# A change to a kernel

A Trainium2 kernel in raw Bass. Each change is traced through the code before it is run; then its result is given, and at the end why.

## The inputs

From the reference program:

~~~python
D_MODEL = 1024
BATCH = 1
SEQ = 1024
DEPTH = 2
DEC_BATCH = 8
DEC_SEQ = 1
PAST_LEN = 8192
PAGE_SIZE = 128
N_MIXERS = 2
N_S5_LAYERS = (DEPTH + 1) // 2
N_CONV_LAYERS = DEPTH // 2
S5_WIDTH = D_MODEL
S5_GROUP_CH = 16
S5_GROUPS = S5_WIDTH // S5_GROUP_CH
S5_STATE = 64
D_CONV = D_MODEL
CONV_W = 3
D_FF = 2816
ALPHA = (2.0 * DEPTH) ** 0.25
BETA = (8.0 * DEPTH) ** -0.25
LN_EPS = 1e-5
kernel_name = "hybrid_s5_shortconv_convffn_decode_step"
~~~

The reference program's inputs, by name, type and shape:

~~~text
x_prompt: float32 [1, 1024, 1024]
x_sample: float32 [8, 1, 1024]
c_prompt: float32 [1, 1024]
c_sample: float32 [8, 1024]
state_s5_re: float32 [1, 8, 64, 64]
state_s5_im: float32 [1, 8, 64, 64]
state_conv: float32 [1, 8, 2, 1024]
state_ffn: float32 [2, 8, 2, 5632]
w_ada: float32 [1024, 12288]
b_ada: float32 [12288]
s5_w_in: float32 [1, 1024, 1024]
s5_lam_re: float32 [1, 64, 64]
s5_lam_im: float32 [1, 64, 64]
s5_log_dt: float32 [1, 64]
s5_b_re: float32 [1, 64, 64, 16]
s5_b_im: float32 [1, 64, 64, 16]
s5_c_re: float32 [1, 64, 16, 64]
s5_c_im: float32 [1, 64, 16, 64]
s5_d: float32 [1, 1024]
s5_w_glu: float32 [1, 1024, 2048]
sc_w_in: float32 [1, 1024, 3072]
sc_conv_w: float32 [1, 3, 1024]
sc_w_out: float32 [1, 1024, 1024]
ffn_w_up: float32 [2, 1024, 5632]
ffn_conv_w: float32 [2, 3, 5632]
ffn_conv_b: float32 [2, 5632]
ffn_w_down: float32 [2, 2816, 1024]
ln_g: float32 [2, 2, 1024]
ln_b: float32 [2, 2, 1024]
~~~

## The kernel

This version passes the check below. Parts that the changes do not touch are left out, as marked.

~~~python
import math
from contextlib import ExitStack
import numpy as np
import concourse.bass as bass
from concourse import mybir
F32 = mybir.dt.float32
F32R = mybir.dt.float32r
I32 = mybir.dt.int32
ALU = mybir.AluOpType
ACT = mybir.ActivationFunctionType
D = 1024
KC = 8
SEQ = 1024
NS = 8
NT = SEQ + NS
TH = NT // 3
PT2 = SEQ - 2 * TH
DFF = 2816
FC = DFF // 128
G = 64
GC = 16
P = 64
NP_ = G // 2
L = 8
NCH = SEQ // L
ALPHA = 4.0 ** 0.25
EPS = 1e-5
ADA0 = 16
NADA = 96 - ADA0
U_S5, U_GLU, U_UP, U_SC = 8, 16, 4, 6
NU = U_S5 + U_GLU + 2 * (FC * 2 + FC) + 8 * 3 + 8
UP_GLU = U_S5
UP_F0 = UP_GLU + U_GLU
UP_SC = UP_F0 + 2 * FC
UP_F1 = UP_SC + 24
N_GLU = U_S5
N_F0 = N_GLU + U_GLU
N_SC = N_F0 + 3 * FC
# ... lines 39 to 42 left out
PK_WT, PK_CA, PK_BD, PK_CD, PK_ROT = 0, 1024, 2176, 2432, 2688
PK = PK_ROT + 1024
KPH = 9
def bc(ap, shape):
    return ap.to_broadcast(shape)
def trunk_kernel(nc, xT, cT, wada, bada, wstream, lam, bT, cS, dT, h0T, ident, eye16, pmask, lnp,
                 cwf, cwc, stf, stc, yT, sfin, ssm, fb, fs1, cb, cs1):
    ctx = ExitStack()
    with ctx:
        def sem(name):
            return ctx.enter_context(nc.semaphore(name))
        def sb(name, shape, dt=F32, stack=ctx):
            return stack.enter_context(nc.sbuf_tensor(name, shape, dt))
        pack_dram = nc.dram_tensor("s5_pack", (KC, 128, PK), F32, kind="Internal").ap()
        k0_dram = nc.dram_tensor("s5_k0", (KC, 128, 128), F32, kind="Internal").ap()
        HH = sb("HH", [128, KC, NT], F32R)
        HL = sb("HL", [128, KC, NT], F32R)
        RAW = sb("RAW", [128, 2, 1024])
        ew = ExitStack()
        AW = sb("AW", [128, 8, 1024], F32, ew)
        ew.close()
        WH = sb("WH", [128, 4, 1024], F32R)
        WL = sb("WL", [128, 4, 1024], F32R)
        ADA = sb("ADA", [128, 2, 1024])
        MOD = sb("MOD", [128, 96, 9])
        BADA = sb("BADA", [128, 96])
        SC = sb("SC", [128, KC, 9])
        IDN = sb("IDN", [128, 128])
        ONES = sb("ONES", [128, 128])
        ZERO = sb("ZERO", [128, 1])
        EPST = sb("EPST", [128, 1])
        LNP = sb("LNP", [128, 4, 2, KC])
        LC = sb("LC", [128, 4, KC])
        CWC = sb("CWC", [128, KC, 3])
        STC = sb("STC", [128, KC, 2, NS])
        CB = sb("CB", [128, KC, 10])
        early = ExitStack()
        UALL = sb("UALL", [128, KC, NT], F32, early)
        AP_ = sb("AP_", [128, 2, NP_, KPH], F32, early)
        RHO = sb("RHO", [128, NP_], F32, early)
        H0 = sb("H0", [128, 2, NP_, NS], F32, early)
        SSM = H0
        SFIN = sb("SFIN", [128, 2, NP_], F32, early)
        DSK = sb("DSK", [128, KC], F32, early)
        E16 = sb("E16", [128, GC], F32, early)
        PM = sb("PM", [128, 4, NS], F32, early)
        ea = ExitStack()
        PKA = sb("PKA", [128, PK], F32, ea)
        LAM = sb("LAM", [128, 3, NP_], F32, ea)
        BR = sb("BR", [128, 2, NP_, GC], F32, ea)
        CR = sb("CR", [128, 2, NP_, GC], F32, ea)
        BB = sb("BB", [128, 2, NP_, GC], F32, ea)
        AR = sb("AR", [128, 2, NP_, L], F32, ea)
        UP7 = sb("UP7", [128, 2, 7, NP_], F32, ea)
        Q = sb("Q", [128, 24, NP_], F32, ea)
        QI = sb("QI", [128, NP_], I32, ea)
        BD = sb("BD", [128, 2, 4, 2, GC], F32, ea)
        KR = sb("KR", [128, 128], F32, ea)
        TP = sb("TP", [128, 2, 4 * KPH * GC], F32, ea)
        RP = sb("RP", [128, 256], F32, ea)
        XSB = sb("XSB", [128, SEQ], F32, ea)
        XTB = sb("XTB", [128, SEQ], F32, ea)
        XS = sb("XS", [128, KC, NS], F32, ea)
        HS = sb("HS", [128, KC, NS], F32, ea)
        XIN = [UALL[:, 6, 0:SEQ], XSB[:, :]] + [UALL[:, k, 0:SEQ] for k in range(KC - 2)]
        XT = [UALL[:, 7, 0:SEQ], XTB[:, :]]
        FIRST = [UALL[:, 0:2, 0:1024], UALL[:, 2:4, 0:1024], UALL[:, 4:6, 0:1024], ADA[:, :, :],
                 PKA[:, 0:2048].rearrange("p (a n) -> p a n", a=2), AW[:, 4:6], AW[:, 6:8], AW[:, 2:4]]
        EV = [t[0:9, 512 * i:512 * (i + 1)] for t in (BB[:, :, :, :].rearrange("p a b c -> p (a b c)"),
                                                      TP[:, :, :].rearrange("p a b -> p (a b)")) for i in range(2)]
        RT = [Q[:, 8 * i:8 * (i + 1), :].rearrange("p a b -> p (a b)") for i in range(3)] + [RP[:, :]]
# ... lines 114 to 116 left out
        PKB = sb("PKB", [128, PK], F32, eb)
        UF = sb("UF", [128, L, NCH], F32, eb)
        UTOK = sb("UTOK", [128, 8, L, GC], F32, eb)
        UT = sb("UT", [128, 8, NCH], F32, eb)
        TQ = sb("TQ", [128, 4, 4, NCH], F32, eb)
        GS = sb("GS", [128, 2, 4, NCH + 1], F32, eb)
        TT = sb("TT", [128, 8, 128], F32, eb)
        UM = sb("UM", [128, 4, NS], F32, eb)
        SQ_ = sb("SQ_", [128, 8, 4 * NS], F32, eb)
        YT = UTOK[:, :, :, :].rearrange("p a b c -> p (a b c)").rearrange("p (s n) -> p s n", s=L)
        eb.close()
        early.close()
        X = sb("X", [128, KC, NT])
        eh = ExitStack()
        HBUF = sb("HBUF", [128, 2, KC, TH], F32, eh)
        HB = [HBUF[:, 0], HBUF[:, 1]]
        eh.close()
        GH = sb("GH", [128, 4, NT], F32R)
        GL = sb("GL", [128, 4, NT], F32R)
        ROWS = sb("ROWS", [128, 4, NT + 2])
        CWF = sb("CWF", [128, FC, 2, 4])
        STF = sb("STF", [128, FC * 2, 2, NS])
        FB = sb("FB", [128, FC * 2, 10])
        FSA = sb("FSA", [128, KC, NS])
        SMP = sb("SMP", [128, 2, KC, NS])
# ... lines 142 to 144 left out
        LSQ = rows_flat[:, 0:KC * TH].rearrange("p (k t) -> p k t", k=KC)
        LT = rows_flat[:, KC * TH:KC * TH + 4 * TH].rearrange("p (k t) -> p k t", k=4)
        BK = [ctx.enter_context(nc.psum_tensor(f"bank{i}", [128, 512], F32)) for i in range(8)]
# ... lines 148 to 167 left out
        s_dev = sem("down_bank_taken")
        s_h = sem("h_ready")
        s_ones = sem("masks_ready")
        s_pw = sem("power_tables_ready")
# ... lines 172 to 207 left out
        s_late = sem("late_constants_loaded")
        s_row = sem("rows_used")
        s_conv = sem("gate_conv_ready")
        s_gelu = sem("gelu_ready")
        s_prod = sem("product_ready")
        s_ghi = sem("product_hi_written")
        s_g2 = sem("hidden_chunk_ready")
        s_xr = sem("residual_ready")
        s_mean = sem("mean_done")
        s_cent = sem("centered")
        s_sq = sem("squares_ready")
        s_var = sem("variance_done")
        s_sd = sem("deviation_ready")
        s_xn = sem("normalized")
        s_hh = sem("h_half_modulated")
        s_xup = sem("alpha_x_ready")
        s_y2 = sem("output_chunk_ready")
        s_st = sem("state_loaded")
        s_out = sem("outputs_stored")
        s_fout = sem("ffn_state_stored")
        N_CST, N_CST2 = 3, 12
        block = ctx.enter_context(nc.Block())
        @block.sync
        def _(sp):
            sp.dma_start(SC[:, :, :], cT).then_inc(s_c, 16)
            for i in range(8):
                sp.dma_start(FIRST[i], wada[2 * i:2 * i + 2, :, :].rearrange("a p n -> p a n")).then_inc(s_first[i], 16)
                if i == 3:
                    for dst, src in ((BADA[:, :], bada), (IDN[:, :], ident), (LAM[:, :, :], lam)):
                        sp.dma_start(dst, src).then_inc(s_cst, 16)
            for k in range(2):
# ... lines 239 to 242 left out
            for dst, src in ((XS[:, :, :], xT[:, :, SEQ:NT]), (LNP[:, :, :, :], lnp),
# ... lines 244 to 246 left out
                sp.dma_start(dst, src).then_inc(s_cst2, 16)
            def load_unit(n, slot):
                sp.wait_ge(s_unit, n - 1)
                sp.dma_start(RAW[:, slot, :], wstream[bass.ds(n, 1), :, :].rearrange("a p n -> p (a n)"))\
                    .then_inc(s_raw[slot], 16)
            def load_ada(u, slot):
                sp.wait_ge(s_ada, u - 1)
                sp.dma_start(ADA[:, slot, :], wada[bass.ds(ADA0 + u, 1), :, :].rearrange("a p n -> p (a n)"))\
                    .then_inc(s_adain[slot], 16)
# ... lines 256 to 258 left out
            for u in range(2):
                sp.dma_start(ADA[:, u, :], wada[ADA0 + u, :, :]).then_inc(s_adain[u], 16)
            load_unit(2, 0)
            load_unit(3, 1)
            with sp.Fori(0, KC // 2) as a:
                for q in range(2):
                    j = 2 * a + q
                    load_unit(j + 4, q)
                    load_ada(j + 2, q)
                    sp.wait_ge(s_kr, j + 1)
                    sp.dma_start(k0_dram[bass.ds(j, 1), :, :].rearrange("a p n -> p (a n)"), KR[:, :]).then_inc(s_krd, 16)
# ... lines 270 to 281 left out
            def load_pack(j, at, n, s):
                sp.dma_start(PKB[:, at:at + n],
                             pack_dram[bass.ds(j, 1), :, at:at + n].rearrange("a p n -> p (a n)")).then_inc(s, 16)
            def s5_loads(j, first):
                if not first:
                    sp.wait_ge(s_e, j)
                load_pack(j, PK_WT, 1024, s_wtl)
                if not first:
                    sp.wait_ge(s_bu, j)
                load_pack(j, PK_BD, 256, s_wtl)
                if not first:
                    sp.wait_ge(s_tu, j)
                kd = k0_dram[bass.ds(j, 1), :, :].rearrange("a (g c) n -> c (a g) n", c=GC)
                for s in range(L):
                    sp.dma_start(TT[GC * s:GC * (s + 1), :, GC * s:128], kd[:, :, 0:128 - GC * s]).then_inc(s_tl, 16)
                if not first:
                    sp.wait_ge(s_g, j)
                load_pack(j, PK_ROT, 1024, s_rl)
                if not first:
                    sp.wait_ge(s_y, j)
                load_pack(j, PK_CA, 1152, s_cal)
                load_pack(j, PK_CD, 256, s_cal)
            s5_loads(0, True)
            with sp.Fori(1, KC) as j:
                s5_loads(j, False)
            sp.wait_ge(s_hl, KC)
            sp.dma_start(sfin, SFIN[:, :, :]).then_inc(s_out, 16)
            sp.dma_start(ssm, SSM[:, :, :, :]).then_inc(s_out, 16)
            sp.wait_ge(s_out, 32)
            sp.dma_start(X[:, :, :], xT).then_inc(s_xl, 16)
            sp.dma_start(CWF[:, :, :, :], cwf[0]).then_inc(s_late, 16)
            sp.dma_start(STF[:, :, :, :], stf[0]).then_inc(s_late, 16)
            with sp.Fori(0, 4) as a:
                for b in range(4):
                    load_unit(12 + 4 * a + b, b % 2)
                    load_ada(10 + 4 * a + b, b % 2)
            with sp.Fori(0, 10) as a:
                for b in range(6):
                    load_unit(28 + 6 * a + b, b % 2)
                    if b < 4:
                        load_ada(26 + 4 * a + b, b % 2)
            with sp.Fori(0, 7) as a:
                for b in range(2):
                    load_unit(88 + 2 * a + b, b)
                    load_ada(66 + 2 * a + b, b)
            with sp.Fori(51, NU // 2) as a:
                for b in range(2):
                    load_unit(2 * a + b, b)
            sp.wait_ge(s_y2, 1)
            sp.dma_start(cb, CB[:, :, :]).then_inc(s_out, 16)
            sp.dma_start(cs1, STC[:, :, 1, :]).then_inc(s_out, 16)
            sp.dma_start(fb[1], FB[:, :, :]).then_inc(s_out, 16)
            sp.dma_start(fs1[1], STF[:, :, 1, :]).then_inc(s_out, 16)
            for t in range(3):
                sp.wait_ge(s_y2, KC * (t + 1))
                sp.dma_start(yT[:, :, TH * t:TH * (t + 1)], X[:, :, TH * t:TH * (t + 1)]).then_inc(s_out, 16)
            sp.wait_ge(s_out, 16 * 9)
        @block.gpsimd
        def _(pool):
            pool.memset(ZERO[:, :], 0.0)
            pool.memset(EPST[:, :], EPS)
            pool.memset(ONES[:, :], 1.0 / D).then_inc(s_ones, 1)
            pool.drain()
            pool.wait_ge(s_adaev, 1)
            def split_unit(n, slot):
                pool.wait_ge(s_raw[slot % 2], 8 * (n - slot % 2) + 16)
                pool.tensor_tensor(WH[:, slot, :], RAW[:, slot % 2, :], bc(ZERO[:, :], [128, 1024]), ALU.add).then_inc(s_hi, 1)
                pool.wait_ge(s_hi, n + 1)
                pool.tensor_tensor(WL[:, slot, :], RAW[:, slot % 2, :], WH[:, slot, :].bitcast(F32), ALU.subtract)\
                    .then_inc(s_unit, 1)
            R = PKA[:, PK_ROT:PK_ROT + 1024].rearrange("p (a b c) -> p a b c", a=2, b=4)
            pool.memset(R[:, 0, :, 0:1], 1.0)
            pool.memset(R[:, 1, :, 0:1], 0.0)
            pool.drain()
            def rotations(j, first):
                if not first:
                    pool.wait_ge(s_pkr, 16 * j)
                for lv in range(6):
# ... lines 360 to 365 left out
                    pool.tensor_tensor(t[3], R[:, 1, :, 0:m], ur, ALU.mult)
                    pool.drain()
                    pool.tensor_tensor(R[:, 0, :, m:2 * m], t[0], t[1], ALU.subtract)
                    last = pool.tensor_tensor(R[:, 1, :, m:2 * m], t[2], t[3], ALU.add)
                    if lv < 5:
                        pool.drain()
                last.then_inc(s_rtab, 1)
            for n in range(4):
# ... lines 374 to 386 left out
            pool.memset(GS[:, :, :, 0:1], 0.0).then_inc(s_ones, 1)
            with pool.Fori(0, 3) as a:
                for b in range(4):
                    pool.wait_ge(s_up, 3 * (4 * a + b) + 3 * 9)
# ... lines 391 to 395 left out
                    def ups_(k):
                        nonlocal u
                        for _ in range(k):
                            u += 1
                            seq.append((s_up, 3 * u))
# ... lines 401 to 411 left out
            used = users()
            assert len(used) == NU
            def straight(lo, hi):
                for n in range(lo, hi):
                    pool.wait_ge(*used[n - 4])
                    split_unit(n, n % 4)
            def looped(lo, count):
                with pool.Fori(0, count) as a:
                    for q in range(12):
                        s, v = used[lo + q - 4]
                        step = 24 if s is s_up else 48
                        assert used[lo + q - 4 + 12 * (count - 1)] == (s, v + step * (count - 1))
                        pool.wait_ge(s, v + step * a)
                        split_unit(lo + q + 12 * a, (lo + q) % 4)
            def residual(li):
                for t in range(3):
                    pool.wait_ge(s_h, 3 * li + t + 1)
                    for k in range(KC):
                        xk = X[:, k, TH * t:TH * (t + 1)]
                        m = pool.tensor_scalar(xk, xk, LC[:, 2, k:k + 1], LC[:, 3, k:k + 1], ALU.mult, ALU.add)
                m.then_inc(s_xup, 1)
            straight(N_F0, N_F0 + 4)
            residual(0)
            straight(N_F0 + 4, N_F0 + 12)
            looped(N_F0 + 12, 4)
            straight(N_F0 + 60, N_SC + 4)
            residual(1)
            straight(N_SC + 4, N_F1 + 4)
            residual(2)
            straight(N_F1 + 4, N_F1 + 12)
            looped(N_F1 + 12, 4)
            straight(N_F1 + 60, NU)
        @block.tensor
        def _(pe):
            def ada_block(o, slot, count):
                pe.wait_ge(s_adain[slot], 16 * count)
                for i in range(KC):
                    m = pe.matmul(o, ADA[:, slot, 128 * i:128 * (i + 1)], SC[:, i, :], start=i == 0, stop=i == KC - 1)
                m.then_inc(s_ada, 1)
            def up_unit(n, slot, u, wait_bank=True, ada=None):
                pe.wait_ge(s_unit, n + 1)
                par = slot % 2
                for t in range(3):
                    if wait_bank:
                        pe.wait_ge(s_ev, 3 * u + t - 5)
                    if t == 2 and ada is not None:
                        ada_block(BK[3 * par + 2][:, TH:TH + 9], par, ada)
                    o = BK[3 * par + t][:, 0:TH]
                    for k in range(KC):
                        wh = WH[:, slot, 128 * k:128 * (k + 1)]
                        wl = WL[:, slot, 128 * k:128 * (k + 1)]
                        hh, hl = HH[:, k, TH * t:TH * (t + 1)], HL[:, k, TH * t:TH * (t + 1)]
                        pe.matmul(o, wh, hh, start=k == 0, stop=False)
                        pe.matmul(o, wh, hl, start=False, stop=False)
# ... lines 466 to 511 left out
            def s5_inputs(j, first=False, second=False):
                pe.wait_ge(s_uf, j + 1)
                if not first and not second:
                    pe.wait_ge(s_hl, j - 1)
                for h in range(2):
# ... lines 517 to 526 left out
                pe.wait_ge(s_utev, 2 * j + 2)
                if not first:
                    pe.wait_ge(s_rot, j)
                for q in range(4):
# ... lines 531 to 536 left out
            def s5_toeplitz(j):
                pe.wait_ge(s_tl, 128 * (j + 1))
                for g2 in range(2):
                    for q in range(4):
                        m = pe.matmul(BK[2 + g2][:, 128 * q:128 * (q + 1)], UT[:, 2 * q + g2, :], TT[:, 2 * q + g2, :],
                                      start=q == 0, stop=False, skip_group_check=True)
                m.then_inc(s_tu, 1)
                pe.wait_ge(s_um, j + 1)
                for pl in range(2):
                    m = pe.matmul(BK[6][:, 32 * pl:32 * (pl + 1)], PKB[:, PK_BD + 128 * pl:PK_BD + 128 * (pl + 1)],
                                  UM[:, :, :].rearrange("p a b -> p (a b)"), start=True, stop=True)
                m.then_inc(s_bu, 1)
            def s5_outputs(j):
# ... lines 550 to 554 left out
                for g2 in range(2):
                    rows = slice(64 * g2, 64 * (g2 + 1))
                    for q in range(4):
                        for pl in range(2):
# ... lines 559 to 572 left out
            def scan_step(j, first):
                s5_inputs(j + 1, second=first)
                s5_outputs(j)
                s5_toeplitz(j + 1)
            scan_step(0, True)
            with pe.Fori(1, KC - 1) as j:
                scan_step(j, False)
            pe.wait_ge(s_ysd, KC - 1)
            s5_outputs(KC - 1)
            pe.wait_ge(s_hl, KC)
            with pe.Fori(0, 4) as a:
                for q in range(4):
                    n = N_GLU + 4 * a + q
                    up_unit(n, q, UP_GLU + 4 * a + q, ada=(UP_GLU + q) // 2 + 1 + 2 * a)
            def down_third(slot, d, g0, t):
                for o in range(KC):
                    i = KC * t + o
                    pe.wait_ge(s_dev, d + i + 1)
                    out = BK[6 + i % 2][:, 0:TH]
                    for q in range(2):
                        sl = (slot + q) % 4
                        wh, wl = WH[:, sl, 128 * o:128 * (o + 1)], WL[:, sl, 128 * o:128 * (o + 1)]
                        gh, gl = GH[:, g0 + q, TH * t:TH * (t + 1)], GL[:, g0 + q, TH * t:TH * (t + 1)]
                        pe.matmul(out, wh, gh, start=q == 0, stop=False)
                        pe.matmul(out, wh, gl, start=False, stop=False)
                        m = pe.matmul(out, wl, gh, start=False, stop=q == 1)
                    m.then_inc(s_down, 1)
            def down_pair(n, slot, d, chunks_ready, g0):
                pe.wait_ge(s_unit, n + 2)
                pe.wait_ge(s_g2, chunks_ready)
                for t in range(3):
                    down_third(slot, d, g0, t)
            def mean(li, t, dev):
                if dev is None or t == 2:
                    pe.wait_ge(s_xr, li + 1)
                else:
                    pe.wait_ge(s_dev, dev + KC * (t + 1) + 2)
                for k in range(KC):
                    m = pe.matmul(BK[t][:, 0:TH], ONES[:, :], X[:, k, TH * t:TH * (t + 1)], start=k == 0, stop=k == KC - 1)
                m.then_inc(s_mean, 1)
            def variance(li, t):
                pe.wait_ge(s_sq, 3 * li + t + 1)
                for k in range(KC):
                    m = pe.matmul(BK[3 + t][:, 0:TH], ONES[:, :], LSQ[:, k, :], start=k == 0, stop=k == KC - 1)
                m.then_inc(s_var, 1)
            def layer_norm_sums(li, up_done, pair=None):
                dev = None
                if pair is not None:
                    n, slot, dev, chunks_ready, g0 = pair
                    pe.wait_ge(s_unit, n + 2)
                    pe.wait_ge(s_g2, chunks_ready)
                    down_third(slot, dev, g0, 0)
                    down_third(slot, dev, g0, 1)
                pe.wait_ge(s_ev, 3 * up_done)
                mean(li, 0, dev)
                if pair is not None:
                    down_third(slot, dev, g0, 2)
                mean(li, 1, dev)
                variance(li, 0)
                mean(li, 2, dev)
                variance(li, 1)
                variance(li, 2)
            def first_two(n0, u0, h_from):
                pe.wait_ge(s_unit, n0 + 2)
                for t in range(3):
                    pe.wait_ge(s_h, h_from + t)
                    for q in range(2):
                        slot = (n0 + q) % 4
                        if t == 2 and u0 < NADA:
                            ada_block(BK[3 * q + 2][:, TH:TH + 9], q, u0 // 2 + 1)
                        o = BK[3 * q + t][:, 0:TH]
                        for k in range(KC):
                            wh = WH[:, slot, 128 * k:128 * (k + 1)]
                            wl = WL[:, slot, 128 * k:128 * (k + 1)]
                            hh, hl = HH[:, k, TH * t:TH * (t + 1)], HL[:, k, TH * t:TH * (t + 1)]
                            pe.matmul(o, wh, hh, start=k == 0, stop=False)
                            pe.matmul(o, wh, hl, start=False, stop=False)
                            m = pe.matmul(o, wl, hh, start=False, stop=k == KC - 1)
                        m.then_inc(s_up, 1)
            def hidden_phase(n0, u0, d0, c0, up_n, groups, h_from):
                def ada(u, a=0):
                    return u // 2 + 1 + 4 * a if u < NADA else None
                first_two(n0, u0, h_from)
                for q in range(2, up_n):
                    up_unit(n0 + q, (n0 + q) % 4, u0 + q, ada=ada(u0 + q))
                per = up_n + 2
                if up_n == 4:
                    with pe.Fori(0, (groups - 1) // 2) as a:
                        for h in range(2):
                            for q in range(up_n):
# ... lines 663 to 687 left out
        def _(act):
# ... lines 689 to 694 left out
            for k in range(KC):
                act.wait_ge(s_xin[k], 16)
                if k >= 2:
                    act.wait_ge(s_xfree, k - 1)
                act.activation(XT[k % 2], XIN[k], ACT.Identity, bias=MOD[:, k, 0:1],
                               scale=LC[:, 0, k:k + 1]).then_inc(s_hx, 1)
            def take_mod(u, bank):
                return act.activation(MOD[:, bass.ds(ADA0 + u, 1), :].rearrange("p a b -> p (a b)"),
                                      bank[:, TH:TH + 9], ACT.Identity, bias=BADA[:, bass.ds(ADA0 + u, 1)])
            def take_u(n, par):
                for t in range(3):
                    act.wait_ge(s_up, 3 * n + t + 1)
                    if t == 2:
                        take_mod(n, BK[3 * par + 2])
                    act.activation(UALL[:, n, TH * t:TH * (t + 1)],
                                   BK[3 * par + t][:, 0:TH], ACT.Copy).then_inc(s_ev, 1)
            def take_params(j):
                if j:
                    act.wait_ge(s_pk, 16 * j)
                for pl in range(2):
                    act.wait_ge(s_wt, 2 * j + pl + 1)
                    act.activation(PKA[:, PK_WT + 512 * pl:PK_WT + 512 * (pl + 1)], BK[6 + pl][:, :], ACT.Copy)\
                        .then_inc(s_wtev, 1)
                act.wait_ge(s_bdt, j + 1)
                act.activation(PKA[:, PK_BD:PK_BD + 256], BK[7][:, 0:256], ACT.Copy).then_inc(s_bdtev, 1)
# ... lines 720 to 722 left out
            def s5_stage(j, first):
# ... lines 724 to 729 left out
                for h in range(2):
                    act.wait_ge(s_ut, 2 * j + h + 1)
                    if not first:
                        act.wait_ge(s_tu, j)
                    act.activation(UT[:, 4 * h:4 * h + 4, :].rearrange("p g n -> p (g n)"), BK[4 + h][:, :], ACT.Copy)\
                        .then_inc(s_utev, 1)
            def s5_take(j):
                act.wait_ge(s_y, j + 1)
                yv = YT.rearrange("p s (q g c) -> p g q s c", q=4, g=2)
                for g2 in range(2):
                    act.activation(yv[:, g2], BK[2 + g2][:, :].rearrange("p (q s c) -> p q s c", q=4, s=L),
                                   ACT.Gelu_apprx_tanh).then_inc(s_yt, 1)
                hv = HH[:, bass.ds(j, 1), 0:SEQ].rearrange("p a (n s) -> p (a s) n", s=L)
                act.wait_ge(s_yb, 2 * j + 2)
                act.wait_ge(s_ysd, j + 1)
# ... lines 745 to 749 left out
            s5_stage(0, True)
            with act.Fori(0, KC - 1) as j:
                s5_stage(j + 1, False)
                s5_take(j)
            s5_take(KC - 1)
            act.wait_ge(s_xl, 16)
            def glu_rows(n, first):
                if not first:
                    act.wait_ge(s_row, n)
                for vg in range(2):
                    for t in range(3):
                        act.wait_ge(s_up, 3 * UP_GLU + 6 * n + 3 * vg + t + 1)
                        m = act.activation((T0, T1)[vg][:, TH * t:TH * (t + 1)], BK[3 * vg + t][:, 0:TH],
                                           (ACT.Copy, ACT.Sigmoid)[vg])
                        if t == 2:
                            m = take_mod(UP_GLU + 2 * n + vg, BK[3 * vg + 2])
                        m.then_inc(s_ev, 1)
            glu_rows(0, True)
            with act.Fori(1, KC) as n:
                glu_rows(n, False)
            def layer_norm(li, last):
                def squares(t):
                    act.wait_ge(s_cent, 3 * li + t + 1)
                    if t:
                        act.wait_ge(s_var, 3 * li + t)
                    act.activation(LSQ, X[:, :, TH * t:TH * (t + 1)], ACT.Square).then_inc(s_sq, 1)
                def deviation(t):
                    if t:
                        act.wait_ge(s_xn, 3 * li + t)
                    act.wait_ge(s_var, 3 * li + t + 1)
                    act.activation(LT[:, 1, :], BK[3 + t][:, 0:TH], ACT.Sqrt, bias=EPST[:, :]).then_inc(s_sd, 1)
                def modulate(t):
                    act.wait_ge(s_xn, 3 * li + t + 1)
                    if t == 2 and not last:
                        act.wait_ge(s_h, 3 * li + 1)
                    for k in range(KC):
                        xk = X[:, k, TH * t:TH * (t + 1)]
                        if last:
                            act.activation(xk, xk, ACT.Identity, bias=LC[:, 3, k:k + 1], scale=LC[:, 2, k:k + 1]).then_inc(s_y2, 1)
                        else:
                            m = act.activation(HB[t % 2][:, k, :], xk, ACT.Identity, bias=LC[:, 1, k:k + 1], scale=LC[:, 0, k:k + 1])
                            if k % 4 == 3:
                                m.then_inc(s_hh, 1)
                squares(0)
                squares(1)
                deviation(0)
                modulate(0)
                squares(2)
                deviation(1)
                modulate(1)
                deviation(2)
                modulate(2)
            def ffn_rows(c, u, rows_done, first, mods):
                act.wait_ge(s_g2, rows_done)
                for vg in range(2):
                    Tr, Ur = (T0, U0) if vg == 0 else (T1, U1)
                    row = 2 * c + vg
                    cwr = CWF[:, :, :, :].rearrange("p a b c -> p (a b) c")
                    for t in range(3):
                        act.wait_ge(s_up, 3 * u + 2 * t + vg + 1 if first else 3 * (u + vg) + t + 1)
                        b = BK[3 * vg + t]
                        act.activation(Ur[:, 2 + TH * t:2 + TH * (t + 1)], b[:, 0:TH], ACT.Copy)
                        if t == 2:
# ... lines 813 to 815 left out
                        act.activation(Tr[:, TH * t:TH * (t + 1)], b[:, 0:TH], ACT.Identity,
                                       bias=cwr[:, bass.ds(row, 1), 3:4].rearrange("p a b -> p (a b)"),
                                       scale=cwr[:, bass.ds(row, 1), 2:3].rearrange("p a b -> p (a b)")).then_inc(s_ev, 1)
            def ffn_gelu(c_all, slot, c_gelu):
                act.wait_ge(s_conv, c_gelu)
                act.activation(T1, T1, ACT.Gelu_apprx_tanh).then_inc(s_gelu, 1)
                act.wait_ge(s_prod, c_all)
                act.activation(GH[:, slot, :], T0, ACT.Copy).then_inc(s_ghi, 1)
            def ffn(u0, c0, gel0):
                def one(slot, c, first=False):
                    ffn_rows(c, u0 + 2 * c, c0 + c, first, u0 < NADA)
                    ffn_gelu(c0 + c + 1, slot, gel0 + c + 1)
                for c in range(2):
                    one(c, c, first=c == 0)
                with act.Fori(0, 5) as a:
                    for h in range(4):
                        one((2 + h) % 4, 4 * a + 2 + h)
# ... lines 833 to 847 left out
            act.wait_ge(s_late, 32)
            act.wait_ge(s_h, 3)
            ffn(UP_F0, C_F0, 0)
            layer_norm(1, False)
            act.wait_ge(s_h, 6)
            act.dma_start(fb[0], FB[:, :, :]).then_inc(s_fout, 16)
            act.dma_start(fs1[0], STF[:, :, 1, :]).then_inc(s_fout, 16)
# ... lines 855 to 859 left out
            act.wait_ge(s_late, 64)
            act.wait_ge(s_h, 9)
            ffn(UP_F1, C_F1, FC)
            layer_norm(3, True)
        @block.vector
        def _(dve):
            ts, tt, stt = dve.tensor_scalar, dve.tensor_tensor, dve.scalar_tensor_tensor
            fence = dve.drain
            M, A, S_ = ALU.mult, ALU.add, ALU.subtract
            def q(i):
                return Q[:, i, :]
            MAGIC = 12582912.0
            def rounded(out, x, scale, add=0.0):
                ts(out, x, scale, add, M, A)
                fence()
                ts(out, out, MAGIC, None, A)
                fence()
                ts(out, out, MAGIC, None, S_)
                fence()
            def exact_exp(out, x, n, r, p):
# ... lines 880 to 900 left out
            def cmul(o, a, b, t, conj=False):
                tt(t[0], a[0], b[0], M)
                tt(t[1], a[1], b[1], M)
                tt(t[2], a[0], b[1], M)
                tt(t[3], a[1], b[0], M)
                fence()
                tt(o[0], t[0], t[1], S_)
                tt(o[1], t[2], t[3], A)
                fence()
            dve.wait_ge(s_cst, 16 * N_CST)
            LR, LI, LD = LAM[:, 0, :], LAM[:, 1, :], LAM[:, 2, :]
# ... lines 912 to 939 left out
            fence()
            tt(q(13), q(13), q(15), S_)
            tt(q(14), q(14), q(16), S_)
            fence()
            tmp4 = [q(i) for i in range(20, 24)]
# ... lines 945 to 973 left out
            fence()
            dve.tensor_copy(HH[:, :, SEQ:NT], HS[:, :, :])
            fence()
            tt(HL[:, :, SEQ:NT], HS[:, :, :], HH[:, :, SEQ:NT].bitcast(F32), S_)
            for k in range(KC):
                dve.wait_ge(s_hx, k + 1)
                dve.tensor_copy(HH[:, k, 0:SEQ], XT[k % 2])
                fence()
                tt(HL[:, k, 0:SEQ], XT[k % 2], HH[:, k, 0:SEQ].bitcast(F32), S_).then_inc(s_xfree, 1)
            ts(q(0), ap(0, 1), -1.0, None, A)
            tt(q(1), LR, LR, M)
# ... lines 985 to 991 left out
            fence()
            dve.reciprocal(q(1), q(1))
            tt(q(2), q(7), q(3), A)
            tt(q(4), q(8), q(5), S_)
# ... lines 996 to 1012 left out
            def s5_params(j, first):
# ... lines 1014 to 1032 left out
                CA = [PKA[:, PK_CA + 576 * pl:PK_CA + 576 * (pl + 1)].rearrange("p (a b c) -> p a b c", a=4, b=KPH)
                      for pl in range(2)]
                fence()
                if not first:
                    dve.wait_ge(s_pk, 16 * j)
                    dve.wait_ge(s_k0, j)
# ... lines 1039 to 1041 left out
                fence()
                tt(CA[0], t[0], t[1], S_)
                fence()
                tt(t[0], av9(0), cv9(1), M)
                tt(t[1], av9(1), cv9(0), M)
                fence()
                tf = [TP[:, i, :] for i in range(2)]
                stt(PKA[:, PK_CA + 576:PK_CA + 1152], tf[0], -1.0, tf[1], M, S_)
                CD = PKA[:, PK_CD:PK_CD + 256].rearrange("p (x a b c) -> p x a b c", x=2, a=4, b=2)
                for g2 in range(2):
                    rows = slice(64 * g2, 64 * (g2 + 1))
                    for pl in range(2):
                        dve.tensor_copy(BD[rows, pl, :, g2, :], BB[rows, pl, prs, :])
                        last = ts(CD[rows, pl, :, g2, :], CR[rows, pl, prs, :], 1.0 - 2 * pl, None, M)
                last.then_inc(s_bd, 1)
                dve.wait_ge(s_k0, j + 1)
                if not first:
                    dve.wait_ge(s_krd, 16 * j)
                dve.tensor_copy(KR[:, GC:128], BK[6][:, GC:128])
                stt(KR[:, 0:GC], E16[:, :], DSK[:, bass.ds(j, 1)], BK[6][:, 0:GC], M, A).then_inc(s_kr, 1)
                R = PKA[:, PK_ROT:PK_ROT + 1024].rearrange("p (a b c) -> p a b c", a=2, b=4)
# ... lines 1063 to 1069 left out
                fence()
                tt(R[:, 0, :, 64:128], t[0], t[1], S_)
                tt(R[:, 1, :, 64:128], t[2], t[3], A).then_inc(s_rot6, 1)
            s5_params(0, True)
            with dve.Fori(1, KC) as j:
                s5_params(j, False)
            def masked_u(j, first):
                if not first:
                    dve.wait_ge(s_bu, j)
                tt(UM[:, :, :], PM[:, :, :], bc(UALL[:, bass.ds(j, 1), SEQ:NT], [128, 4, NS]), M).then_inc(s_um, 1)
            def s5_states(j, first):
                dve.wait_ge(s_e, j + 1)
                dve.wait_ge(s_rl, 16 * (j + 1))
                RC = PKB[:, PK_ROT:PK_ROT + 512].rearrange("p (a b) -> p a b", a=4)
                RS = PKB[:, PK_ROT + 512:PK_ROT + 1024].rearrange("p (a b) -> p a b", a=4)
                ER, EI = (BK[i][:, :].rearrange("p (a b) -> p a b", a=4) for i in range(2))
# ... lines 1086 to 1091 left out
                tt(v[0], v[0], v[1], A)
                tt(v[2], v[2], v[3], S_)
                fence()
                for p in range(4):
# ... lines 1096 to 1099 left out
            def s5_states_out(j, first):
                RC = PKB[:, PK_ROT:PK_ROT + 512].rearrange("p (a b) -> p a b", a=4)
                RS = PKB[:, PK_ROT + 512:PK_ROT + 1024].rearrange("p (a b) -> p a b", a=4)
# ... lines 1103 to 1105 left out
                fence()
                if not first:
                    dve.wait_ge(s_y, j)
                tt(GS[:, 0, :, 1:NCH + 1], v[0], v[2], S_)
                fence()
                tt(v[0], v[1], RS, M)
# ... lines 1112 to 1124 left out
                dve.tensor_copy(SFIN[:, :, prs], GS[:, :, :, NCH])
                tt(w[0], w[0], w[1], S_)
                tt(w[2], w[2], w[3], A)
                fence()
                tt(SSM[:, 0, prs, :], BK[6][:, 0:32].rearrange("p (a b) -> p a b", a=4), w[0], A)
                tt(SSM[:, 1, prs, :], BK[6][:, 32:64].rearrange("p (a b) -> p a b", a=4), w[2], A).then_inc(s_g, 1)
            def s5_split(j):
# ... lines 1132 to 1138 left out
                stt(SQ_[:, 6, 0:8], us, DSK[:, bass.ds(j, 1)], SQ_[:, 5, 0:8], M, A).then_inc(s_ysd, 1)
                lv = HL[:, bass.ds(j, 1), 0:SEQ].rearrange("p a (n s) -> p (a s) n", s=L)
                hv = HH[:, bass.ds(j, 1), 0:SEQ].rearrange("p a (n s) -> p (a s) n", s=L).bitcast(F32)
                for h in range(2):
                    dve.wait_ge(s_hhy, 2 * j + h + 1)
                    tt(lv[:, 4 * h:4 * h + 4, :], BK[4 + h][:, :].rearrange("p (s n) -> p s n", s=4), hv[:, 4 * h:4 * h + 4, :], S_)
                dve.wait_ge(s_ysg, j + 1)
                hs = HH[:, bass.ds(j, 1), SEQ:NT].rearrange("p a b -> p (a b)")
                ls = HL[:, bass.ds(j, 1), SEQ:NT].rearrange("p a b -> p (a b)")
                dve.tensor_copy(hs, SQ_[:, 6, 8:16])
                fence()
                tt(ls, SQ_[:, 6, 8:16], hs.bitcast(F32), S_).then_inc(s_hl, 1)
            dve.wait_ge(s_ones, 3)
            masked_u(0, True)
# ... lines 1153 to 1155 left out
            def scan_step(j, more):
                s5_states(j, False)
                s5_split(j - 1)
                s5_states_out(j, False)
                if more:
                    masked_u(j + 1, False)
            with dve.Fori(1, KC - 1) as j:
                scan_step(j, True)
            scan_step(KC - 1, False)
            s5_split(KC - 1)
            dve.wait_ge(s_xl, 16)
            with dve.Fori(0, KC) as n:
                xn = X[:, bass.ds(n, 1), :].rearrange("p a b -> p (a b)")
                gm = MOD[:, bass.ds(16 + n, 1), :].rearrange("p a b -> p (a b)")
# ... lines 1170 to 1179 left out
            def ln_constants(li, last):
                g, b = LNP[:, li, 0, :], LNP[:, li, 1, :]
                al = 1.0 if last else ALPHA
                fence()
                ts(LC[:, 2, :], g, al, None, M)
                ts(LC[:, 3, :], b, al, None, M)
                if not last:
                    sh, sc = (MOD[:, 8 * (3 * li + 3) + 8 * i:8 * (3 * li + 3) + 8 * (i + 1), 0] for i in range(2))
                    stt(LC[:, 0, :], sc, 1.0, g, A, M)
                    stt(LC[:, 1, :], sc, 1.0, b, A, M)
                    fence()
                    tt(LC[:, 1, :], LC[:, 1, :], sh, A)
                fence()
            def take_third(d, gsec, t):
                w = TH if t < 2 else PT2
                for o in range(KC):
                    i = KC * t + o
                    b = BK[6 + i % 2]
                    dve.wait_ge(s_down, d + i + 1)
                    if t == 2:
                        tt(FSA[:, o, :], FSA[:, o, :], b[:, PT2:TH], A)
                    xo = X[:, o, TH * t:TH * t + w]
                    stt(xo, b[:, 0:w], MOD[:, gsec + o, 0:1], xo, M, A).then_inc(s_dev, 1)
            def take_down(d, gsec):
                for t in range(3):
                    take_third(d, gsec, t)
            def end_down(gsec):
                fence()
                tt(FSA[:, :, :], FSA[:, :, :], MOD[:, gsec:gsec + 8, 1:9], M)
                fence()
                tt(X[:, :, SEQ:NT], X[:, :, SEQ:NT], FSA[:, :, :], A)
                fence()
                dve.memset(FSA[:, :, :], 0.0).then_inc(s_xr, 1)
            def layer_norm(li, last, d=None, gsec=None):
                cols = [slice(TH * t, TH * (t + 1)) for t in range(3)]
                def center(t):
                    dve.wait_ge(s_mean, 3 * li + t + 1)
                    tt(X[:, :, cols[t]], X[:, :, cols[t]], bc(BK[t][:, 0:TH].unsqueeze(1), [128, KC, TH]), S_).then_inc(s_cent, 1)
                def scale(t):
                    dve.wait_ge(s_sd, 3 * li + t + 1)
                    dve.reciprocal(LT[:, 2, :], LT[:, 1, :])
                    fence()
                    stt(LT[:, 3, :], LT[:, 2, :], -0.5, LT[:, 2, :], M, M)
                    fence()
                    stt(LT[:, 3, :], BK[3 + t][:, 0:TH], EPS, LT[:, 3, :], A, M)
                    fence()
                    stt(LT[:, 2, :], LT[:, 3, :], 1.5, LT[:, 2, :], A, M)
                    fence()
                    tt(X[:, :, cols[t]], X[:, :, cols[t]], bc(LT[:, 2:3, :], [128, KC, TH]), M).then_inc(s_xn, 1)
                def split(t):
                    hb = HB[t % 2]
                    if t == 2:
                        xs = X[:, :, SEQ:NT]
                        gb = [bc(LNP[:, li, i, :].unsqueeze(2), [128, KC, NS]) for i in range(2)]
                        o = 8 * (3 * li + 3)
                        fence()
                        tt(SMP[:, 0], xs, gb[0], M)
                        fence()
                        tt(SMP[:, 0], SMP[:, 0], gb[1], A)
                        fence()
                        stt(SMP[:, 1], MOD[:, o + 8:o + 16, 1:9], 1.0, SMP[:, 0], A, M)
                        fence()
                        dve.wait_ge(s_hh, 2 * (3 * li + t) + 2)
                        tt(hb[:, :, PT2:TH], SMP[:, 1], MOD[:, o:o + 8, 1:9], A)
                        fence()
                    for h in range(2):
                        dve.wait_ge(s_hh, 2 * (3 * li + t) + h + 1)
                        dve.tensor_copy(HH[:, 4 * h:4 * h + 4, cols[t]], hb[:, 4 * h:4 * h + 4, :])
                    fence()
                    if t == 2:
                        dve.memset(U0[:, 0:2], 0.0)
                        dve.memset(U1[:, 0:2], 0.0)
                    tt(HL[:, :, cols[t]], hb, HH[:, :, cols[t]].bitcast(F32), S_).then_inc(s_h, 1)
                if d is not None:
                    take_third(d, gsec, 0)
                    take_third(d, gsec, 1)
                center(0)
                if d is not None:
                    take_third(d, gsec, 2)
                    end_down(gsec)
                center(1)
                ln_constants(li, last)
                scale(0)
                center(2)
                if not last:
                    split(0)
                scale(1)
                scale(2)
                if not last:
                    split(1)
                    split(2)
            def hidden_split(c_all, slot):
                dve.wait_ge(s_ghi, c_all)
                tt(GL[:, slot, :], T0, GH[:, slot, :].bitcast(F32), S_).then_inc(s_g2, 1)
            def ffn_work(cc, u0, c0, gel0, slot):
                cwr = CWF[:, :, :, :].rearrange("p a b c -> p (a b) c")
                for vg in range(2):
                    Tr, Ur = (T0, U0) if vg == 0 else (T1, U1)
                    row = 2 * cc + vg
# ... lines 1279 to 1290 left out
            def ffn(u0, c0, d0, gel0, gsec, xup):
                for c in range(2):
                    ffn_work(c, u0, c0, gel0, c)
                dve.wait_ge(s_xup, xup)
                with dve.Fori(0, 5) as a:
                    for h in range(2):
                        ffn_work(4 * a + 2 + 2 * h, u0, c0, gel0, (2 + 2 * h) % 4)
                        if h == 0:
                            dve.wait_ge(s_ev, 3 * (u0 + 8) + 24 * a)
                        take_down(d0 + 48 * a + 24 * h, gsec)
                        ffn_work(4 * a + 3 + 2 * h, u0, c0, gel0, (3 + 2 * h) % 4)
# ... lines 1302 to 1334 left out
def _features(a):
    a = np.moveaxis(a, -1, 0)
    return np.ascontiguousarray(np.moveaxis(a.reshape((-1, 128) + a.shape[1:]), 0, 1))
def _up_units(w):
    return w.reshape(KC, 128, -1, 128).transpose(2, 1, 0, 3).reshape(-1, 128, 1024)
def _down_units(w):
    return w.reshape(-1, 128, 1024)
def _phase(ups, downs, up_n):
    groups = len(downs) // 2
    ups = ups.reshape(groups, up_n, 128, 1024)
    downs = downs.reshape(groups, 2, 128, 1024)
    parts = [ups[0]]
    for i in range(1, groups):
        parts += [ups[i], downs[i - 1]]
    return parts + [downs[-1]]
def _pairs(a):
    a = a.reshape((NP_, 2, P) + a.shape[2:])
    return np.moveaxis(a, 0, 2).reshape((128, NP_) + a.shape[3:])
def kernel(**inputs):
    import concourse.bacc as bacc
    from concourse.bass_utils import run_bass_kernel_spmd
    v = {k: np.asarray(a) for k, a in inputs.items()}
# ... lines 1357 to 1392 left out
    for name, a in ins.items():
        arrays[f"in_{name}"] = np.ascontiguousarray(a)
        args[name] = nc.dram_tensor(f"in_{name}", a.shape, F32, kind="ExternalInput").ap()
    for name, shape in outs.items():
        args[name] = nc.dram_tensor(f"out_{name}", shape, F32, kind="ExternalOutput").ap()
# ... lines 1398 to 1400 left out
    def tokens(a):
        return a.transpose(2, 1, 0).reshape(a.shape[2], -1)
    def groups(a):
        a = a.reshape((2, P) + a.shape[1:])
        return np.moveaxis(a, 2, 0).reshape((G, P) + a.shape[3:])
    def rows(a):
        a = a.reshape(128, FC, 2, -1)
        return a.transpose(3, 2, 1, 0).reshape(a.shape[3], 2 * DFF)
# ... lines 1409 to 1423 left out
~~~

## The check

Each version is built for the chip and then run in the instruction-level simulator with its race detector on. The run must end, and the outputs must be finite and agree with the reference within bounds. A version can fail by a data race, a semaphore race, a deadlock, NaN or inf, wrong values, a read of memory that it has not written, or a refusal by the build. The simulator fills memory that was never written with NaN and refuses most reads of bytes that still belong to an earlier tile.

## Change 1, to the kernel above

~~~diff
--- before.py
+++ after.py
@@ -10,6 +10,7 @@
 ACT = mybir.ActivationFunctionType
 D = 1024
 KC = 8
+KD = 5
 SEQ = 1024
 NS = 8
 NT = SEQ + NS
@@ -220,6 +221,8 @@
         s_sd = sem("deviation_ready")
         s_xn = sem("normalized")
         s_hh = sem("h_half_modulated")
+        s_hhi = sem("h_hi_ready")
+        s_hlo = sem("h_lo_by_pool_ready")
         s_xup = sem("alpha_x_ready")
         s_y2 = sem("output_chunk_ready")
         s_st = sem("state_loaded")
@@ -320,11 +323,16 @@
                     load_unit(28 + 6 * a + b, b % 2)
                     if b < 4:
                         load_ada(26 + 4 * a + b, b % 2)
-            with sp.Fori(0, 7) as a:
+            for b in range(4):
+                load_unit(88 + b, b % 2)
+                load_ada(66 + b, b % 2)
+            load_unit(92, 0)
+            load_unit(93, 1)
+            with sp.Fori(0, 5) as a:
                 for b in range(2):
-                    load_unit(88 + 2 * a + b, b)
-                    load_ada(66 + 2 * a + b, b)
-            with sp.Fori(51, NU // 2) as a:
+                    load_unit(94 + 2 * a + b, b)
+                    load_ada(70 + 2 * a + b, b)
+            with sp.Fori(52, NU // 2) as a:
                 for b in range(2):
                     load_unit(2 * a + b, b)
             sp.wait_ge(s_y2, 1)
@@ -425,7 +433,12 @@
                         split_unit(lo + q + 12 * a, (lo + q) % 4)
             def residual(li):
                 for t in range(3):
-                    pool.wait_ge(s_h, 3 * li + t + 1)
+                    c = slice(TH * t, TH * (t + 1))
+                    pool.wait_ge(s_hhi, 3 * li + t + 1)
+                    pool.tensor_tensor(HL[:, KD:KC, c], HB[t % 2][:, KD:KC], HH[:, KD:KC, c].bitcast(F32), ALU.subtract)\
+                        .then_inc(s_hlo, 1)
+                    if t == 2:
+                        pool.wait_ge(s_h, 3 * li + 3)
                     for k in range(KC):
                         xk = X[:, k, TH * t:TH * (t + 1)]
                         m = pool.tensor_scalar(xk, xk, LC[:, 2, k:k + 1], LC[:, 3, k:k + 1], ALU.mult, ALU.add)
@@ -628,14 +641,18 @@
                 if pair is not None:
                     down_third(slot, dev, g0, 2)
                 mean(li, 1, dev)
+                if pair is None:
+                    mean(li, 2, dev)
                 variance(li, 0)
-                mean(li, 2, dev)
+                if pair is not None:
+                    mean(li, 2, dev)
                 variance(li, 1)
                 variance(li, 2)
             def first_two(n0, u0, h_from):
                 pe.wait_ge(s_unit, n0 + 2)
                 for t in range(3):
                     pe.wait_ge(s_h, h_from + t)
+                    pe.wait_ge(s_hlo, h_from + t)
                     for q in range(2):
                         slot = (n0 + q) % 4
                         if t == 2 and u0 < NADA:
@@ -777,11 +794,14 @@
                     if t:
                         act.wait_ge(s_xn, 3 * li + t)
                     act.wait_ge(s_var, 3 * li + t + 1)
-                    act.activation(LT[:, 1, :], BK[3 + t][:, 0:TH], ACT.Sqrt, bias=EPST[:, :]).then_inc(s_sd, 1)
+                    act.activation(LT[:, 1, :], BK[3 + t][:, 0:TH], ACT.Ln, bias=EPST[:, :])
+                    act.drain()
+                    act.activation(LT[:, 2, :], LT[:, 1, :], ACT.Exp, scale=-0.5).then_inc(s_sd, 1)
                 def modulate(t):
                     act.wait_ge(s_xn, 3 * li + t + 1)
                     if t == 2 and not last:
                         act.wait_ge(s_h, 3 * li + 1)
+                        act.wait_ge(s_hlo, 3 * li + 1)
                     for k in range(KC):
                         xk = X[:, k, TH * t:TH * (t + 1)]
                         if last:
@@ -792,9 +812,12 @@
                                 m.then_inc(s_hh, 1)
                 squares(0)
                 squares(1)
+                if not li:
+                    squares(2)
                 deviation(0)
                 modulate(0)
-                squares(2)
+                if li:
+                    squares(2)
                 deviation(1)
                 modulate(1)
                 deviation(2)
@@ -1217,8 +1240,6 @@
                     tt(X[:, :, cols[t]], X[:, :, cols[t]], bc(BK[t][:, 0:TH].unsqueeze(1), [128, KC, TH]), S_).then_inc(s_cent, 1)
                 def scale(t):
                     dve.wait_ge(s_sd, 3 * li + t + 1)
-                    dve.reciprocal(LT[:, 2, :], LT[:, 1, :])
-                    fence()
                     stt(LT[:, 3, :], LT[:, 2, :], -0.5, LT[:, 2, :], M, M)
                     fence()
                     stt(LT[:, 3, :], BK[3 + t][:, 0:TH], EPS, LT[:, 3, :], A, M)
@@ -1244,12 +1265,13 @@
                         fence()
                     for h in range(2):
                         dve.wait_ge(s_hh, 2 * (3 * li + t) + h + 1)
-                        dve.tensor_copy(HH[:, 4 * h:4 * h + 4, cols[t]], hb[:, 4 * h:4 * h + 4, :])
+                        m = dve.tensor_copy(HH[:, 4 * h:4 * h + 4, cols[t]], hb[:, 4 * h:4 * h + 4, :])
+                    m.then_inc(s_hhi, 1)
                     fence()
                     if t == 2:
                         dve.memset(U0[:, 0:2], 0.0)
                         dve.memset(U1[:, 0:2], 0.0)
-                    tt(HL[:, :, cols[t]], hb, HH[:, :, cols[t]].bitcast(F32), S_).then_inc(s_h, 1)
+                    tt(HL[:, 0:KD, cols[t]], hb[:, 0:KD], HH[:, 0:KD, cols[t]].bitcast(F32), S_).then_inc(s_h, 1)
                 if d is not None:
                     take_third(d, gsec, 0)
                     take_third(d, gsec, 1)
@@ -1259,8 +1281,11 @@
                     end_down(gsec)
                 center(1)
                 ln_constants(li, last)
+                if d is None:
+                    center(2)
                 scale(0)
-                center(2)
+                if d is not None:
+                    center(2)
                 if not last:
                     split(0)
                 scale(1)
~~~

### Trace

1. The diff in order.
 - `KD = 5`; semaphores `s_hhi`, `s_hlo` added.
 - Sync: loads of units 88 to 103 and ada 66 to 79 reordered.
 - Pool `residual`: writes `HL[:, KD:KC, c]` from `HB` and `HH`; waits moved to `s_hhi`, plus `s_h` at t=2.
 - PE: `mean(li, 2)` earlier when `pair is None`; `first_two` also waits `s_hlo`.
 - Act `deviation`: Ln, drain, Exp into `LT[:, 2]`; `modulate(2)` waits `s_hlo`; `squares(2)` earlier for li=0.
 - DVE: reciprocal removed; copies increment `s_hhi`; HL only for 0:KD; `center(2)` earlier when `d is None`.

2. Are the load counts complete? The straight part loads units 88..91 with ada 66..69, then 92 and 93. The loop gives 94+2a+b for a=0..4, so 94..103, with ada 70..79. The next loop starts at 2·52=104. NU = 8+16+132+24+8 = 188, so it ends at 187. Parities: 92 and 94 in slot 0, ada 70 in slot 0. The last ada row is 16+79=95. No unit is missed or doubled.

3. Can the new Pool work deadlock with these loads? N_SC = 24+66 = 90, and Pool splits up to unit 93 before `residual(1)`. UP_SC = 8+16+44 = 68. `load_ada(70)` waits `s_ada >= 69`, which needs ada 68, done at t=2 of `first_two`; that now waits `s_hlo` from `residual(1)`. In the old load order unit 93 stood behind ada 70, which would have made a cycle. The new order issues units 92 and 93 first: they wait only `s_unit >= 91` and 92. Before them, `load_ada(69)` needs `s_ada >= 68`, met by ada 67 in the last F0 up unit. No cycle.

4. The later trips: unit 94+i goes before ada 70+i, which waits `s_ada >= 69+i`, that is, ada 68+i, run by up unit 90+i. For the six-up SC layout that unit is already loaded: i=0 needs unit 90, i=9 needs unit 99 with 103 loaded. Part of the phase code is left out, but the ada order relative to units is only looser than before.

5. The same question for `residual(0)`: units 24..27 must be split first. The sync loop `sp.Fori(0, 4)` issues unit 27 after `load_ada(24)`, which waits `s_ada >= 23`, met by GLU up unit 22. Ada 25 comes after unit 27. For `residual(2)`, UP_F1 = 92 exceeds NADA = 80, and no ada load remains beyond unit 103. Final down pairs finish without `modulate(2)`, since `take_third(..., 2)` and `end_down` precede `center(1)`. Act's new wait on `s_hlo` is therefore reachable.

6. Does Pool read finished data? `m = dve.tensor_copy(HH[:, 4 * h:4 * h + 4, cols[t]], ...)`; the last m is h=1, covering k=4..7. Pool reads k=5..7, wholly inside that copy. HB comes from Act, ordered by `s_hh` before the copy and hence through `s_hhi`. At t=2 the DVE sample columns `hb[:, :, PT2:TH]` are followed by `fence()` before the copies. Ordered.

7. Who may overwrite HB while Pool reads? At t=2 Act rewrites HB[0], after `act.wait_ge(s_hlo, 3 * li + 1)`, Pool's t=0 read; DVE's sample write follows `s_hh` and inherits it. HBUF is 2·8·344·4 = 22016 bytes and its stack is closed before GH (16512 bytes) and GL, so GH and the first 5504 bytes of GL can share it. Act writes GH only after `ffn_rows` has waited for all three thirds of `s_up`; the t=2 matmuls follow `pe.wait_ge(s_hlo, h_from + t)`. GL follows `s_ghi`. The short-convolution body and the `h_from` arguments are left out; its ups pass through the same `first_two`.

8. HL: DVE writes k 0..4 and Pool 5..7, disjoint. The first PE readers wait both semaphores; later `up_unit`s follow on PE. Old PE readers of HL precede the mean matmuls, whose `s_mean` DVE waited on before `s_hhi`; the Trainium skill says MATMULs start and complete in program order.

9. X in `residual`: Pool rewrites thirds while DVE and Act work. At `s_hhi` = 3li+t+1 Act's `modulate(t)` has read third t. DVE's `scale(2)` precedes `split(1)`; t=0 writes columns 0..343, away from 688..1031. At t=2 DVE's sample reads of X precede its copies by fences. `take_down` still waits `s_xup`. Closed.

10. The `deviation` chain: Ln writes LT1, `act.drain()`, Exp reads LT1, writes LT2 and increments `s_sd`. DVE then reads LT2. For t>0, `s_xn` at 3li+t says the previous scaling read of LT2 finished. For t=0, `s_var` follows `squares(0)`, which follows `s_cent`, after DVE's earlier row work. LT2 lies beside LT1 in the same row storage, which Act already wrote at this point.

11. Is the value right? exp(-0.5·ln(v+EPS)) is the reciprocal root, as `bias=EPST` applies inside Ln. The Newton lines form (1.5 − 0.5(v+EPS)r²)r from LT2. The Trainium skill's activation page measures exp off by up to 165 ULP; one Newton step squares such an error away. v+EPS is positive, so no NaN. Both functions share a table set, and loads are placed by the compiler.

12. LN order for li=0: PE mean 0,1,2 then variances; DVE center 0,1, constants, center 2, scale 0; Act squares 0,1,2 then deviation. `squares(2)` needs `s_cent` 3, given before `scale(0)`, and `s_var` 2, given by variance(1) after `squares(1)`. No loop. BK[2] is free after `s_ev >= 3 * up_done`, and the mean and variance banks differ. For li>0 the old order stands: `center(2)` after `scale(0)`, and Act's `squares(2)` after `modulate(0)`. The calls choosing `pair` and `d` are left out.

13. Legality: Pool touches SBUF only, and its output is F32R like `WL`, with partition dim 0 and two free dims. LN li=3 reaches neither `split` nor the `s_hlo` wait.

14. Weighing: the riskiest access is Pool's read of HB while Act reuses HB[0], closed by `act.wait_ge(s_hlo, 3 * li + 1)`; the riskiest wait is the ada cycle, closed by loading 92 and 93 ahead. No fault was found, so a pass is forecast, with doubt left by the omitted lines.

Verdict before the run: it passes the check (chance of passing: 87 in 100).

### Result

The version passed the check.

## Why change 1 passed

A near version deadlocked:

~~~text
DeadlockException: Deadlock detected!
simulate(): machine quiescent with 61 timeline(s) still parked — deadlock:
  core 0 I-10557: parked on SemWait { wait: SyncWait { sync_type: semaphore, id: 192, ant_name: Some("h_lo_by_pool_ready"), wait_mode: sem_ge_imm, wait_value: Some(4), wait_reg: None }, receive_overhead_ns: 8 }
  core 0 I-12892: parked on SemWait { wait: SyncWait { sync_type: semaphore, id: 190, ant_name: Some("h_half_modulated"), wait_mode: sem_ge_imm, wait_value: Some(12), wait_reg: None }, receive_overhead_ns: 7 }
[cut]
~~~

From that version to this one:

~~~diff
--- before.py
+++ after.py
@@ -324,9 +324,14 @@
                     if b < 4:
                         load_ada(26 + 4 * a + b, b % 2)
-            with sp.Fori(0, 7) as a:
+            for b in range(4):
+                load_unit(88 + b, b % 2)
+                load_ada(66 + b, b % 2)
+            load_unit(92, 0)
+            load_unit(93, 1)
+            with sp.Fori(0, 5) as a:
                 for b in range(2):
-                    load_unit(88 + 2 * a + b, b)
-                    load_ada(66 + 2 * a + b, b)
-            with sp.Fori(51, NU // 2) as a:
+                    load_unit(94 + 2 * a + b, b)
+                    load_ada(70 + 2 * a + b, b)
+            with sp.Fori(52, NU // 2) as a:
                 for b in range(2):
                     load_unit(2 * a + b, b)
~~~

The riskiest place is the sync queue around the point where Pool reaches `residual(1)`. The rule comes from the code: a queue stops at a wait, so no load behind it may be needed to satisfy it.

Pool runs `straight(N_F0 + 60, N_SC + 4)` first, which splits units through 93. Only then does it give the `s_hlo` counts 4, 5 and 6, for which `first_two` now waits.

The near version's loop, `load_unit(88 + 2 * a + b, b)` then `load_ada(66 + 2 * a + b, b)`, issues unit 92, ada 70, unit 93. Ada 70 waits for `s_ada` 69, that is for ada block 68, which PE runs at t=2 of the short convolution's `first_two`. That waits for Pool, Pool waits for unit 93, and unit 93 stands behind ada 70. The message fits: a wait for `h_lo_by_pool_ready` 4, which both `first_two` and `modulate(2)` make, so which one is parked is likely only; and `h_half_modulated` 12, which is `split(2)` of li=1 waiting for Act.

`load_unit(92, 0)` and `load_unit(93, 1)` ahead of the shorter loop break the ring: they wait only for `s_unit` 91 and 92. Ada 69 waits for block 67, in the earlier phase. In the kernel before the change this `first_two` waited only for `s_unit` 92, `s_h` and the loads of ada 68 and 69, none of which needs the Pool split of unit 93.

On a chip. No chip run of this version is shown, and a pass in the simulator leaves that open.

The trace in hindsight. The forecast was right. Step 3 decided it: it found the ring through ada 70, unit 93 and `residual(1)`, and the near version's deadlock confirms it. Step 4 is false where it says "the ada order relative to units is only looser than before": ada 70 came right after unit 92 and now comes after unit 94, so it also stands behind the wait for `s_unit` 93. That wait is met by the split of unit 92, before `residual(1)`. Steps 4, 7 and 12 rest partly on left-out phase bodies and calls; the pass settles for the simulator that those hide no fault. Step 11 weighs the error of exp but not that of Ln; the passed comparison settles that for the check.

To carry over. When a consumer gains a wait on an engine that first works through its own queue of loaded units, list every load that engine needs before its signal. Check that none stands on the loading queue behind a load waiting for what that consumer does only behind its new wait.
